# A change to a kernel

A Trainium2 kernel in Tile. Each change is traced through the code before it is run; then its result is given, and at the end why.

## The inputs

From the reference program:

~~~python
D_MODEL = 2048
BATCH = 1
SEQ = 256
DEPTH = 2
HEAD_DIM = 128
ROT_DIM = HEAD_DIM // 4
ROPE_THETA = 500000.0
NORM_EPS = 1e-6
D_FF = 4 * D_MODEL
D_PLE = 256
N_A_LAYERS = DEPTH // 2
N_B_LAYERS = DEPTH - N_A_LAYERS
QBLOCK = 128
NEG_INF = -1e30
FORCE_SCORE = 1e9
TINY = 1e-20
DILATED_GROUPS = ((128, 1), (512, 4), (2048, 16))
HEADS_PER_GROUP_A = D_MODEL // (2 * HEAD_DIM)
NSA_HEADS = D_MODEL // HEAD_DIM
NSA_KV_GROUPS = 4
CMP_LEN = 32
CMP_STRIDE = 16
CMP_HIDDEN = 2 * HEAD_DIM
SLC_LEN = 64
SLC_TOP_N = 16
WIN_LEN = 512
N_NSA_BRANCH = 3
kernel_name = "yoco_dilated_nsa_hybrid"
_drawn_inputs = setup_inputs
def setup_inputs(seed: int = 0) -> dict:
    key = jax.random.key(seed)
    ks = jax.random.split(key, 24)
    f32 = jnp.float32
    def nrm(k, shape, fan_in, scale=1.0):
        return jax.random.normal(k, shape, f32) * (scale * fan_in ** -0.5)
    def gain(k, shape):
        return 1.0 + 0.02 * jax.random.normal(k, shape, f32)
    GA = len(DILATED_GROUPS)
    a_in_cols = 3 * GA * HEADS_PER_GROUP_A * HEAD_DIM
    a_out_rows = HEADS_PER_GROUP_A * HEAD_DIM
    b_q_cols = NSA_HEADS * HEAD_DIM + N_NSA_BRANCH * NSA_HEADS
    kv_cols = 6 * NSA_KV_GROUPS * HEAD_DIM
    return {
        "x": jax.random.normal(ks[0], (BATCH, SEQ, D_MODEL), f32),
        "p": jax.random.normal(ks[1], (DEPTH, BATCH, SEQ, D_PLE), f32),
        "a_w_in": nrm(ks[2], (N_A_LAYERS, D_MODEL, a_in_cols), D_MODEL),
        "a_w_out": nrm(ks[3], (N_A_LAYERS, a_out_rows, D_MODEL), a_out_rows),
        "b_w_qg": nrm(ks[4], (N_B_LAYERS, D_MODEL, b_q_cols), D_MODEL),
        "b_w_out": nrm(ks[5], (N_B_LAYERS, NSA_HEADS * HEAD_DIM, D_MODEL), NSA_HEADS * HEAD_DIM),
        "kv_norm_g": gain(ks[6], (D_MODEL,)),
        "w_kv_shared": nrm(ks[7], (D_MODEL, kv_cols), D_MODEL),
        "cmp_pe_k": 0.1 * jax.random.normal(ks[8], (CMP_LEN, HEAD_DIM), f32),
        "cmp_w1_k": nrm(ks[9], (CMP_LEN * HEAD_DIM, CMP_HIDDEN), CMP_LEN * HEAD_DIM),
        "cmp_w2_k": nrm(ks[10], (CMP_HIDDEN, HEAD_DIM), CMP_HIDDEN, 2.0),
        "cmp_pe_v": 0.1 * jax.random.normal(ks[11], (CMP_LEN, HEAD_DIM), f32),
        "cmp_w1_v": nrm(ks[12], (CMP_LEN * HEAD_DIM, CMP_HIDDEN), CMP_LEN * HEAD_DIM),
        "cmp_w2_v": nrm(ks[13], (CMP_HIDDEN, HEAD_DIM), CMP_HIDDEN, 2.0),
        "attn_norm_g": gain(ks[14], (DEPTH, D_MODEL)),
        "mlp_norm_g": gain(ks[15], (DEPTH, D_MODEL)),
        "mlp_w1": nrm(ks[16], (DEPTH, D_MODEL, D_FF), D_MODEL),
        "mlp_w2": nrm(ks[17], (DEPTH, D_FF, D_MODEL), D_FF, 0.5),
        "ple_norm_g": gain(ks[18], (DEPTH, D_MODEL)),
        "ple_w_gate": nrm(ks[19], (DEPTH, D_MODEL, D_MODEL), D_MODEL),
        "ple_w_proj": nrm(ks[20], (DEPTH, D_PLE, D_MODEL), D_PLE, 0.5),
        "final_norm_g": gain(ks[21], (D_MODEL,)),
    }
def setup_inputs(seed=0):
    import zlib
    import numpy as np
    out = dict(_drawn_inputs(seed))
    spreads = {}
    factors = {'kv_norm_g': 6.148,
     'cmp_pe_k': 4.098,
     'attn_norm_g': 6.448,
     'mlp_norm_g': 3.634,
     'ple_norm_g': 64.0,
     'final_norm_g': 7.596,
     'cmp_pe_v': 8.0}
    for name, (base, spread) in spreads.items():
        noise = np.random.default_rng([zlib.crc32(name.encode()), seed]).standard_normal(out[name].shape)
        drawn = base * np.exp(spread * noise) if base else spread * noise
        out[name] = __import__('jax').numpy.asarray(drawn.astype(out[name].dtype))
    for name, factor in factors.items():
        out[name] = (out[name] * factor).astype(out[name].dtype)
    return out
~~~

## The kernel

This version passes the check below. Parts that the changes do not touch are left out, as marked.

~~~python
import math
from contextlib import ExitStack
import numpy as np
import concourse.bass as bass
import concourse.tile as tile
from concourse import mybir
from concourse._compat import with_exitstack
F32 = mybir.dt.float32
F32R = mybir.dt.float32r
AF = mybir.ActivationFunctionType
ALU = mybir.AluOpType
P = 128
D = 2048
T = 256
KT = D // P
# ... lines 16 to 22 left out
HB = 16
GB = 4
NFB = 4
CH = 1024
ROPE_SWAP = [(j + 16) % 32 for j in range(32)]
WARM_UP = 9
UNIT_AHEAD = (0, 1, 2, 4, 5)
# ... lines 30 to 35 stand in the diff
def halved(ap):
# ... lines 37 to 49 stand in the diff
        got, self.steps = self.steps, kept
        return got
    def advance(self):
        started, self.waiting = self.waiting, []
        going = []
        for g in self.active + started:
            try:
                (self.after if next(g) == "tensor" else going).append(g)
# ... lines 58 to 61 left out
        after, self.after = self.after, []
        for g in after:
            self.begin(g)
    def until(self, cond):
        for _ in range(100):
# ... lines 67 to 70 left out
        raise RuntimeError("a step waits for what no earlier step makes")
    def begin(self, g):
        try:
            next(g)
            self.active.append(g)
        except StopIteration:
            pass
# ... lines 78 to 83 stand in the diff
                g = fn()
                if g is not None:
                    self.begin(g)
                continue
            starting = at < KT // 2
            if starting:
# ... lines 90 to 105 stand in the diff
            self.finish_tensor()
            at += 1
        self.until(lambda: not self.active and not self.waiting)
@with_exitstack
def kernel_body(ctx: ExitStack, tc: tile.TileContext, a: dict, out: bass.AP):
    nc = tc.nc
    ctx.enter_context(tc.manual_schedule())
    prog = Program()
    const = ctx.enter_context(tc.tile_pool(name="const", bufs=1))
    xpool = ctx.enter_context(tc.tile_pool(name="x", bufs=1))
    stat = ctx.enter_context(tc.tile_pool(name="stat", bufs=2))
    tmp = ctx.enter_context(tc.tile_pool(name="tmp", bufs=2))
# ... lines 118 to 120 left out
    pspool = ctx.enter_context(tc.tile_pool(name="ps", bufs=1, space=bass.MemoryType.PSUM))
    cur = {}
    def open_pool(key):
        es = ExitStack()
        cur[key] = es.enter_context(tc.tile_pool(name=key, reuse_waits="tile", bufs=1))
        cur[key + "/es"] = es
    def close_pool(key):
        cur.pop(key)
        cur.pop(key + "/es").close()
    def bank():
        return pspool.tile([P, 512], F32, tag="mm", name="mm", bufs=4)
# ... lines 132 to 139 left out
    def banks2():
        return pspool.tile([P, 2, 512], F32, tag="at", name="at", bufs=2)
# ... lines 142 to 154 left out
    def gain(gi, k):
        return xg0[:, 2 * T + k:2 * T + k + 1] if gi == G_ATTN else gains[:, gi, k:k + 1]
    def load_x(j, order="xTA"):
        nc.sync.dma_start(xp[j], a[order][:, j * 2 * T:(j + 1) * 2 * T])
    def load(n, src):
        t = wpool.tile([P, CH], F32, tag="raw", name="raw", bufs=RAW_BUFS)
        for c in pieces(n) if n == 0 else [slice(0, CH)]:
            nc.sync.dma_start(t[:, c], src[:, c])
        if n < KT // 2 - 1:
            load_x(n + 1)
# ... lines 165 to 180 stand in the diff
                x_a0[1] = early[0]
        return lo
    early = []
    class Norm:
        def __init__(self):
            self.acc, self.n, self.done, self.r, self.col = None, 0, 0, None, None
        def square(self, k, eng=None):
            s = stat.tile([P, T], F32, tag="acc", name="acc") if self.n == 0 else \
                tmp.tile([P, T], F32, tag="sq", name="sq", bufs=3)
# ... lines 190 to 201 left out
        def column(self, parts, ps=None):
# ... lines 203 to 228 left out
        def factor(self, roped=False, rows=False):
# ... lines 230 to 244 left out
            if roped:
                yield
                self.rc = stat.tile([P, T], F32, tag="rc", name="rc", bufs=1)
                self.rs = stat.tile([32, T], F32, tag="rs", name="rs", bufs=1)
# ... lines 249 to 255 left out
    def split_hi(k, gi, eng=None):
# ... lines 257 to 265 left out
    def split_x(k, gi, to, eng=None):
# ... lines 267 to 269 left out
        to[k] = t
    def renorm(k, gi, to, norm):
# ... lines 272 to 274 left out
        split_lo(t, k, gi)
        to[k] = t
        norm.add(s)
    def have(acts, k):
        prog.until(lambda: acts[k] is not None)
        return acts[k]
    def mm_tiles(hi, lo, tiles, run=1):
        for n in range(0, len(tiles), run):
            for ps, col, rhs, first, last in tiles[n:n + run]:
                nc.tensor.matmul(ps, hi[:, col:col + P], rhs, start=first, stop=False)
# ... lines 285 to 293 stand in the diff
    def four_banks():
        parity[0] ^= 1
        if parity[0]:
            return [bank() for _ in range(4)]
        return [p[:, i, :] for p in (banks2(), banks2()) for i in range(2)]
    def delayed(g, n):
        for _ in range(n):
            yield
        yield from g
    def quad(src, nk, acts, done, hooks=None, single_ring=False, late=False, twos=()):
        st = []
        for c in range(nk // 2):
            def step(hi, lo, c=c):
                if c == 0:
                    st.extend([bank() for _ in range(4)] if single_ring else four_banks())
                for i in range(2):
                    have(acts, 2 * c + i)
                mm_tiles(hi, lo, [(st[f], i * 512 + f * P, acts[2 * c + i], 2 * c + i == 0, 2 * c + i == nk - 1)
                                  for f in range(4) for i in range(2)], 2 if c in twos else 1)
                if c < nk // 2 - 1:
                    return []
                return [delayed(done(f, st[f]), f // 2 if late else 0) for f in range(4)]
# ... lines 316 to 318 left out
    def single(src, acts, done, mid=(), ring=bank, twos=()):
        st = []
        for c in range(2):
            def step(hi, lo, c=c):
                if c == 0:
                    st.append(ring())
                tiles = []
                for i in range(8):
                    k = 8 * c + i
                    tiles.append((st[0], i * P, have(acts, k), k == 0, k == KT - 1))
                mm_tiles(hi, lo, tiles, 2 if c in twos else 1)
                return [done(st[0])] if c else []
            prog.chunk(src(c), step)
            if c == 0:
                for fn in mid:
                    prog.op(fn)
    def two_banks(mm):
        if mm:
# ... lines 337 to 342 stand in the diff
            def step(hi, lo, c=c):
                if c == 0:
                    if whole:
                        parity[0] ^= 1
                        st.extend([parity[0], two_banks(parity[0])])
                        st[:] = st[1] + st[:1]
                    else:
                        st.extend(two_banks(ring is bank))
                for i in range(2):
# ... lines 352 to 359 stand in the diff
                        nc.tensor.matmul(st[j], *parts[j][i], start=k == i == 0, stop=k == kt - 1 and i == 2)
                if c < kt // 2 - 1:
                    return []
                return [done(*st)] if whole else [done(j, st[j]) for j in range(2)]
            prog.chunk(src(c), step)
            for fn in (hooks or {}).get(c, ()):
                prog.op(fn)
    def to_head(ps, norm, dst, roped, mark, late=0, lo=None):
        t = sum_halves(ps)
        for _ in range(1 + late):
# ... lines 370 to 406 left out
    def taken_late(f, g, ops=()):
        both = [by_chunk(prog.collect(p)) for p in (f, g)]
        for c in range(0, KT // 2, 2):
            if c == KT // 2 - 2:
                for fn in ops:
                    prog.op(fn)
            for steps in both:
                prog.steps += steps[c] + steps[c + 1]
    def out_proj(src, nk, oT, gi, to, norm, hooks, twos, close):
        def normed(k):
            return renorm(k, gi, to, norm)
        def feature_done(f, ps):
            add_to_x(f, ps)
            yield
            yield from normed(f)
        def new(n):
            return cur["T"].tile([P, D // 2], F32, tag=n, name=n, bufs=1)
        def row_done(q, ps0, ps1, mm):
            y = new("y").rearrange("p (j c) -> p j c", j=2)
# ... lines 426 to 432 stand in the diff
        def chunks(q):
            return lambda c: src[q * (nk // 2) + c]
        quad(chunks(0), nk, oT, feature_done, hooks, True, True, twos)
        prog.op(lambda: parity.__setitem__(0, 1))
        for q in range(1, 4):
            token_major(chunks(q), oT, lambda *ps, q=q: row_done(q, *ps),
                        {2: [close, lambda: open_pool("T")]} if q == 1 else None, whole=True, kt=nk)
# ... lines 440 to 447 stand in the diff
        next(g)
        yield
        yield
        next(g, None)
        yield
        yield
        return w
# ... lines 455 to 459 left out
    def in_pairs(make, q):
        for n in (0, 2):
            gs = [make(4 * q + n + i) for i in range(2)]
            for g in gs:
                next(g)
            yield
            for g in gs:
                next(g, None)
# ... lines 468 to 497 stand in the diff
            if b == 0:
                y[q] = row_tile()
            for j, ps in enumerate((ps0, ps1)):
                if b:
                    nc.vector.tensor_add(y[q][:, j], ps, y[q][:, j])
                else:
                    nc.scalar.copy(y[q][:, j], ps)
# ... lines 505 to 537 stand in the diff
        return cur["h"].tile([P, 2, 512], F32, tag="y", name="y", bufs=4)
    def load_p(layer, to):
        for k in range(2):
            s = cur["h"].tile([P, T], F32, tag="ps", name="ps", bufs=1)
            nc.gpsimd.dma_start(s, a["pT"][layer][:, k * T:(k + 1) * T])
            t = cur["h"].tile([P, 2 * T], F32R, tag="pg", name="pg", bufs=2)
            yield
            yield from split_to(t, s)
            to[k] = t
    def ple(layer, pg, xg, norm, nxt, norm2, last):
# ... lines 548 to 550 left out
        def rows_done(q, ps0, ps1, mm):
            pj[q] = row_tile()
            for j, ps in enumerate((ps0, ps1)):
                nc.scalar.copy(pj[q][:, j], ps)
            return
            yield
        def gate_rows(q, ps0, ps1, mm):
            while norm.col is None:
                yield
            t = cur["j"].tile([P, 2, 512], F32, tag="t", name="t", bufs=1)
            for j, ps in enumerate((ps0, ps1)):
# ... lines 562 to 568 stand in the diff
            yield from in_pairs(squared if last or q < 2 else lambda k: renorm(k, G_KV, nxt, norm2), q)
        def squared(k):
            s = norm2.square(k)
            if last:
                nc.scalar.activation(x[k], x[k], AF.Identity, scale=gains[:, G_FIN, k:k + 1])
# ... lines 574 to 580 left out
        def last_quad(pt):
            kept, ps, xt = [], {}, {}
            halves = [slice(0, T), slice(T, 2 * T)]
            col = {}
            def row(j, k):
                hi, lo = kept[k // 2]
                xk, c = have(xg, k), slice(k % 2 * 512, k % 2 * 512 + 512)
                xh, xl = xk[:, j * P:(j + 1) * P], xk[:, T + j * P:T + (j + 1) * P]
                nc.tensor.matmul(ps[j], xh, hi[:, c], start=k == 0, stop=False)
                nc.tensor.matmul(ps[j], xl, hi[:, c], start=False, stop=False)
                nc.tensor.matmul(ps[j], xh, lo[:, c], start=False, stop=k == KT - 1)
# ... lines 592 to 595 left out
            def sums():
                prog.until(lambda: norm2.done == KT - 4)
                col["ps"] = banks2()
                norm2.column([norm2.acc], col["ps"][:, 1, :])
                for n in ("sv", "sz", "sy", "col"):
                    col[n] = stat.tile([P, 2], F32, tag=n, name=n, bufs=2 if n == "col" else 1)
                both = stat.tile([P, 4], F32, tag="sw", name="sw", bufs=1)
                col["sw"], col["ss"] = both[:, :2], both[:, 2:]
                nc.vector.tensor_scalar(col["sw"], col["ps"][:, 1, :2], 1.0 / D, EPS, op0=ALU.mult, op1=ALU.add)
# ... lines 605 to 616 left out
            def factor(j):
                s, w, v, z, y, r = (col[n][:, j:j + 1] for n in ("ss", "sw", "sv", "sz", "sy", "col"))
                nc.vector.scalar_tensor_tensor(v, s, 1.0 / D, w, op0=ALU.mult, op1=ALU.add)
                nc.vector.tensor_scalar_mul(v, v, 0.5)
                nc.vector.reciprocal(y, z)
                nc.vector.scalar_tensor_tensor(y, y, v, r, op0=ALU.mult, op1=ALU.add)
                nc.vector.reciprocal(r, y)
                return r
            def by_feature(n, rb):
# ... lines 626 to 628 left out
                o, src = outs[q], xp[n].rearrange("p (f t) -> p f t", f=2)[:, :, :P]
# ... lines 630 to 633 left out
            def finish():
# ... lines 635 to 645 left out
                nc.vector.scalar_tensor_tensor(o, xn, r, gain_row["row"], op0=ALU.mult, op1=ALU.mult)
# ... lines 647 to 652 left out
                turned = [turn(1, 0, banks2()[:, 0, :])] + [turn(1, q, bank()) for q in (1, 2)]
# ... lines 654 to 670 left out
                        nc.vector.scalar_tensor_tensor(o, xn, r, gain_row["row"], op0=ALU.mult, op1=ALU.mult)
# ... lines 672 to 675 left out
            for c in range(KT // 2):
                def step(hi, lo, c=c):
                    if c == 0:
                        ps[0], xt[0], ps[1], xt[1] = (bank() for _ in range(4))
                    kept.append((hi, lo))
                    for k in (2 * c, 2 * c + 1):
                        row(0, k)
                    if 0 < c < 4:
                        for k in (2 * c - 2, 2 * c - 1):
                            row(1, k)
                    if c == 5:
                        sums()
                    if c == KT // 2 - 1:
                        finish()
                    return []
                prog.chunk(a["w_gate"][layer * 32 + 24 + c], step)
        def gate_done(k, ps):
# ... lines 693 to 695 left out
            while norm.r is None:
                yield
            nc.vector.tensor_mul(t, t, norm.rb)
# ... lines 699 to 701 left out
            nc.vector.tensor_mul(t, t, pj[k])
            nc.vector.tensor_add(x[k], x[k], t)
            yield
# ... lines 705 to 711 stand in the diff
                pj[4 * q + f] = t
                return
                yield
            if q == 3 and last:
                pt = {}
                def pt_done(j, ps):
                    pt[j] = keep()
                    nc.scalar.copy(pt[j], ps)
# ... lines 720 to 730 left out
            hooks = {4: [lambda: norm.factor(rows=not last)]} if q == 0 else \
                {c: [lambda k=k: split_x(k, G_KV, nxt) for k in (2 * c, 2 * c + 1)] for c in range(4)} if q == 3 else {}
            if q < by_row:
# ... lines 734 to 736 left out
                if q == 1:
                    taken_late(*units)
                elif q:
# ... lines 740 to 742 left out
            quad(gate, KT, xg, lambda f, ps, q=q: gate_done(4 * q + f, ps), hooks)
    n_a0, n_m0, n_p0, n_b1, n_m1, n_p1, n_fin = (Norm() for _ in range(7))
    x_a0, x_m0, x_p0, x_kv, x_a1, x_m1, x_p1 = (new_x() for _ in range(7))
    def start0():
# ... lines 747 to 752 stand in the diff
        cur["mA"] = pa.tile([P, 2, 2 * T], F32, name="mA")
    def tables():
        nc.sync.dma_start(gains, a["gains"])
# ... lines 756 to 768 left out
        s = f32(cur["OA"].tile([P, 2 * T], F32R, tag="oT", name="oT", bufs=HA)) if j else total
# ... lines 770 to 779 left out
    def qk_done(h, i, ps):
# ... lines 781 to 788 left out
        yield from to_head(ps, n_a0, qk[h][:, s * T:(s + 1) * T] if i % 3 else None, True, mark,
                           lo=None if i % 3 else [split[h, i // 3][:, p] for p in range(2)])
    def v_done(u, j, ps):
# ... lines 792 to 797 left out
        v, col = va[u], n_a0.col[:, j:j + 1]
# ... lines 799 to 888 left out
        o = cur["OA"].tile([P, 2 * T], F32R, tag="oT", name="oT", bufs=HA)
# ... lines 890 to 893 left out
    def v_unit(u, hooks=None, ring=bank, first=False):
        token_major(lambda c: a["w_v"][u * 8 + c], x_a0, lambda j, ps: v_done(u, j, ps), hooks, ring, first=first)
    hooks = {c: [lambda k=k: start_x(k) for k in (2 * c + 2, 2 * c + 3)] for c in range(7)}
# ... lines 897 to 899 left out
    for h in range(HA):
# ... lines 901 to 917 left out
        elif u:
            v_unit(u)
    out_proj(a["w_oA"], HA, oT, G_MLP, x_m0, n_m0,
             {0: [lambda: a_pv(HA - 2, True)], 1: [lambda: a_pv(HA - 1, True)]}, (0, 2), lambda: close_pool("A"))
    def plain_rope():
        nc.sync.dma_start(ropeC, a["ropeC"])
# ... lines 924 to 930 stand in the diff
    kvt, zt = {}, {}
    def start1():
        while x_kv[KT - 1] is None or n_b1.r is None:
# ... lines 934 to 939 stand in the diff
            kvt["k", g] = k_tile()
        open_pool("B")
        pb = cur["B"]
# ... lines 943 to 973 left out
    KW = 16 + 2 * T
    def k_tile():
        return cur["O"].tile([P, 2 * KW + 32], F32R, tag="ko", name="ko", bufs=GB)
    def o_tile(h):
        if h == 0:
            return kvt["o0"]
        if h < HB // 2:
            return cur["O"].tile([P, 2 * T], F32R, tag="ob", name="ob", bufs=HB // 2)
        if h >= HB - 4:
            return xap.tile([P, 2 * T], F32R, tag="xa", name="xa")
        g, at = ((0, 0), (0, 2 * T), (1, 2 * T - 64), (2, 2 * T - 128))[h - HB // 2]
# ... lines 985 to 991 left out
    def raw_quad(n, i, hooks=None, twos=()):
        def done(f, ps):
            def mark():
                ready[n] = ready.get(n, 0) + 1
            yield from to_head(ps, n_b1, lambda: zt[n][:, f * T:(f + 1) * T], False, mark, f)
        quad(lambda c: a["w_kv"][i * 8 + c], KT, x_kv, done, hooks, twos=twos)
    def key_unit(n, i, which, at, hooks=None):
        def done(ps0, ps1, mm):
            while "zf" not in zt:
                yield
            w = yield from turned((ps0, ps1), lambda m: zt[at[m]])
            for g in range(GB):
# ... lines 1004 to 1010 stand in the diff
                nc.vector.tensor_mul(k4, src, c4)
                nc.vector.stream_shuffle(sh4, src[:32], ROPE_SWAP)
                nc.vector.tensor_mul(sh4, sh4, s4)
                nc.vector.tensor_add(k4[:32], k4[:32], sh4)
                yield
                t2 = k4.rearrange("p j a r -> p j (a r)")
                nc.scalar.copy(kt_blocks(g, 0, which), t2)
                yield
                nc.vector.tensor_sub(kt_blocks(g, 1, which), t2, f32(kt_blocks(g, 0, which)))
        token_major(lambda c: a["w_kv"][i * 8 + c], x_kv, done, hooks, whole=True)
    def value_unit(n, i, hooks=None):
        def done(j, ps):
            col = n_b1.col[:, j:j + 1]
            if (n, 0) not in kvt:
                value_tiles(n, cur["S"])
            if j:
                nc.scalar.activation(kvt[n, 1], ps, AF.Identity, scale=col)
            else:
                v = kvt[n, 0]
                nc.scalar.activation(v[:, 0], ps, AF.Identity, scale=col)
                yield
                nc.vector.scalar_tensor_tensor(v[:, 1], ps, col, f32(v[:, 0]), op0=ALU.mult, op1=ALU.subtract)
            ready[n, j] = True
        token_major(lambda c: a["w_kv"][i * 8 + c], x_kv, done, hooks, banks2)
    def z_group(n, b):
        prog.until(lambda: ready.get("r" + n) == GB)
        raw, pe, z = zt["r" + n], zt["pe_" + n], zt["z", b % 2]
        zf = zt["zf"][:, b % 2 * 480:(b % 2 + 1) * 480].rearrange("p (g n l) -> p g n l", g=GB, l=8)
        part = list(raw.ap[0])
# ... lines 1040 to 1051 left out
    def compress(n, ring, then):
        st = []
        for c in range(8):
            def step(hi, lo, c=c):
                b = c // 2
                prog.until(lambda: ("z", n, b) in ready)
                z = zt["z", b % 2]
                if c == 0:
                    st.append(ring()[:, :256])
                for i in range(4):
                    zl = z[:, 4 * (c % 2) + i].rearrange("p a g n -> p (a g n)")
                    cols = slice(i * 256, (i + 1) * 256)
                    nc.tensor.matmul(st[0], zl, hi[:, cols], start=c == 0 and i == 0, stop=False)
                    nc.tensor.matmul(st[0], zl, lo[:, cols], start=False, stop=c == 7 and i == 3)
                return [gelu(n, st[0])] if c == 7 else []
            prog.chunk(a["w_c1"][(0 if n == "k" else 8) + c], step)
            if c % 2 == 1:
                m, b = (n, c // 2 + 2) if c < 5 else (then, c // 2 - 2)
# ... lines 1070 to 1076 stand in the diff
            yield
        yield "tensor"
# ... lines 1079 to 1086 stand in the diff
        nc.vector.tensor_mul(t, y, t)
        yield
        nc.scalar.activation(t, t, AF.Tanh, scale=math.sqrt(2.0 / math.pi))
# ... lines 1090 to 1095 left out
        ps = bank()
# ... lines 1097 to 1110 left out
        ps = bank()
# ... lines 1112 to 1126 left out
        ps = bank()
# ... lines 1128 to 1136 left out
        ps = bank()
# ... lines 1138 to 1172 left out
    def gates(hi, lo):
        def go():
# ... lines 1175 to 1196 left out
            for j in range(2):
                nc.scalar.activation(kvt["gs"][:, j], ps[:, j * 64:(j + 1) * 64], AF.Sigmoid,
                                     scale=n_b1.col[:, j:j + 1])
# ... lines 1200 to 1219 left out
    def b_scores(h, ring=bank):
# ... lines 1221 to 1229 left out
        for qp, kp, go, end in ((0, 0, True, False), (1, 0, False, False), (0, 1, False, True)):
            q0, q1 = (q[:, qp * T + j * P:qp * T + (j + 1) * P] for j in range(2))
# ... lines 1232 to 1235 left out
        ps = cur["S"]
        p = ps.tile([P, 3 * T], F32, tag="p", name="p", bufs=2)
        nm = ps.tile([P, 6], F32, tag="nm", name="nm", bufs=3)
        sums = ps.tile([P, 3, 2], F32, tag="sums", name="sums", bufs=3)
# ... lines 1240 to 1243 left out
        parts = ((0, ce[:, :16], first[:, :16], kvt["mc"][:, 0, 0, :]),
# ... lines 1245 to 1249 left out
        for i, dst, src, mask in parts:
# ... lines 1251 to 1254 left out
        for i, dst, src, mask in parts:
# ... lines 1256 to 1279 left out
        for i, src in enumerate((p[:, :P], p[:, T:T + P], p[:, P:T], p[:, 2 * T:2 * T + P],
                                 p[:, T + P:2 * T], p[:, 2 * T + P:], f32(pc))):
# ... lines 1282 to 1294 left out
    pairs = {}
# ... lines 1296 to 1310 left out
    for h in range(HB):
        mid = [lambda h=h: b_pv(h - 4)] if h >= 4 else []
        if h >= 3:
            mid.append(lambda h=h: b_transpose(h - 3))
# ... lines 1315 to 1318 left out
    hooks = {0: [lambda: b_pv(HB - 4, True), lambda: b_transpose(HB - 3)],
             1: [lambda: b_scores(HB - 1, banks2)],
             2: [lambda: b_pv(HB - 3, True), lambda: b_transpose(HB - 2)],
# ... lines 1322 to 1337 stand in the diff
def _feature_major(v):
    k = v.shape[1]
    return v.T.reshape(k // P, P, -1).transpose(1, 0, 2).reshape(P, -1)
def _order():
    return np.arange(T).reshape(T // 4, 2, 2).transpose(1, 0, 2).ravel()
def _tables():
    f = np.float32
    inv = f(500000.0) ** (-np.arange(16, dtype=f) * f(2.0 / 32))
    t = np.arange(T)
# ... lines 1347 to 1352 left out
    order = _order()
# ... lines 1354 to 1361 left out
    halves = [slice(j * P, (j + 1) * P) for j in range(2)]
# ... lines 1363 to 1370 left out
def _layout(i):
# ... lines 1372 to 1374 left out
    a["pT"] = np.stack([_feature_major(i["p"][l, 0]) for l in range(2)])
    gains = [i["attn_norm_g"][0], i["attn_norm_g"][1], i["mlp_norm_g"][0], i["mlp_norm_g"][1],
             i["ple_norm_g"][0], i["ple_norm_g"][1], i["kv_norm_g"], i["final_norm_g"]]
    a["gains"] = np.stack([g.reshape(KT, P).T for g in gains], 1)
    a["xg0"] = np.concatenate([a["xTA"][:, :2 * T], a["gains"][:, G_ATTN]], 1)
    w = i["a_w_in"][0].reshape(D, 3, NGA, HA, DH)
    a["w_qk"] = _singles(w[:, :2].transpose(0, 3, 1, 2, 4).reshape(D, -1))
    v = w[:, 2]
# ... lines 1383 to 1389 stand in the diff
    a["w_proj"] = np.concatenate([_quads(i["ple_w_proj"][l]) for l in range(2)])
    a["w_kv"] = _quads(i["w_kv_shared"])
    qg = i["b_w_qg"][0]
    a["w_q"] = _singles(qg[:, :HB * DH])
    gate = np.concatenate([qg[:, HB * DH:], np.zeros((D, 64 - 3 * HB), np.float32)], 1)
    a["w_g"] = gate.reshape(KT, P, 64).transpose(1, 0, 2).reshape(P, CH)
    a["w_oB"] = _quads(i["b_w_out"][0])
    a["w_c1"] = np.concatenate([i[n].reshape(8, 4, P, 256).transpose(0, 2, 1, 3).reshape(8, P, CH)
# ... lines 1398 to 1419 left out
~~~

## The check

Each version is built for the chip and then run in the instruction-level simulator with its race detector on. The run must end, and the outputs must be finite and agree with the reference within bounds. A version can fail by a data race, a semaphore race, a deadlock, NaN or inf, wrong values, a read of memory that it has not written, or a refusal by the build. The simulator fills memory that was never written with NaN and refuses most reads of bytes that still belong to an earlier tile. Tile gives a tile its slot at its first write; tiles of one tag take their slots in the order in which the code first writes them, while other ready work may be reordered; a deadlock over slots is found when the kernel is built.

## Change 1, to the kernel above

~~~diff
--- before.py
+++ after.py
@@ -30,6 +30,7 @@
 DMA_AHEAD = 7
 SPLIT_AHEAD = 3
 RAW_BUFS, HI_BUFS, LO_BUFS = 4, 6, 5
+MIXED = (2, 5)
 G_ATTN, G_MLP, G_PLE, G_KV, G_FIN = 0, 2, 4, 6, 7
 def f32(ap):
     return ap.bitcast(F32)
@@ -37,13 +38,16 @@
     return ap.rearrange("p (h a s) -> p a h s", h=2, s=2)
 def plain(ap):
     return ap.rearrange("p (a h s) -> p a h s", h=2, s=2)
+class Part:
+    def __init__(self, src=None, make=None, cols=None, held=0):
+        self.src, self.make, self.cols, self.held = src, make, cols, held
 class Program:
     def __init__(self):
         self.steps, self.active, self.waiting, self.after = [], [], [], []
     def op(self, fn):
         self.steps.append((None, fn))
     def chunk(self, src, fn):
-        self.steps.append((src, fn))
+        self.steps.append((src if isinstance(src, Part) else Part(src), fn))
     def collect(self, fn):
         kept, self.steps = self.steps, []
         fn()
@@ -78,6 +82,7 @@
     def run(self, load, copy, sub):
         srcs = [s for s, _ in self.steps if s is not None]
         raw, hi, lo = {}, {}, {}
+        held = []
         loaded = at = copied = subbed = 0
         for src, fn in self.steps:
             if src is None:
@@ -90,16 +95,22 @@
                 self.advance()
             ahead = max(0, min(SPLIT_AHEAD, at - KT // 2 + 2))
             while loaded < len(srcs) and loaded <= at + DMA_AHEAD:
-                if loaded >= RAW_BUFS and loaded - RAW_BUFS >= subbed:
-                    break
-                raw[loaded] = load(loaded, srcs[loaded])
+                if srcs[loaded].make is None:
+                    if len(held) >= RAW_BUFS and held[-RAW_BUFS] >= subbed:
+                        break
+                    raw[loaded] = load(loaded, srcs[loaded].src)
+                    held.append(loaded + srcs[loaded].held)
                 loaded += 1
             while copied < loaded and copied <= at + ahead + (ahead > 0):
-                hi[copied] = copy(copied, raw[copied])
+                if srcs[copied].make is not None:
+                    raw[copied] = srcs[copied].make(raw, copied)
+                hi[copied] = copy(copied, raw[copied], srcs[copied].cols)
                 copied += 1
             while subbed < copied and subbed <= at + ahead:
-                lo[subbed] = sub(subbed, raw.pop(subbed), hi[subbed])
+                lo[subbed] = sub(subbed, raw[subbed], hi[subbed], srcs[subbed].cols)
                 subbed += 1
+            for n in [n for n in raw if n + srcs[n].held < subbed]:
+                del raw[n]
             if not starting:
                 self.advance()
             self.waiting += fn(hi.pop(at), lo.pop(at)) or []
@@ -165,16 +176,16 @@
         return t
     def pieces(n):
         return [slice(0, CH // 2), slice(CH // 2, CH)] if n < 2 else [slice(0, CH)]
-    def copy(n, t):
+    def copy(n, t, cols):
         hi = wpool.tile([P, CH], F32R, tag="hi", name="whi", bufs=HI_BUFS)
-        for i, c in enumerate(pieces(n)):
+        for i, c in enumerate(pieces(n) if cols is None else [cols]):
             nc.scalar.copy(hi[:, c], t[:, c])
             if n == i == 0:
                 early.append(split_hi(1, G_ATTN))
         return hi
-    def sub(n, t, hi):
+    def sub(n, t, hi, cols):
         lo = wpool.tile([P, CH], F32R, tag="lo", name="wlo", bufs=LO_BUFS)
-        for i, c in enumerate(pieces(n)):
+        for i, c in enumerate(pieces(n) if cols is None else [cols]):
             nc.vector.tensor_sub(lo[:, c], t[:, c], f32(hi)[:, c])
             if n == i == 0:
                 split_lo(early[0], 1, G_ATTN)
@@ -285,9 +296,9 @@
             for ps, col, rhs, first, last in tiles[n:n + run]:
                 nc.tensor.matmul(ps[:, :T], lo[:, col:col + P], rhs[:, :T], start=False, stop=last)
     def sum_halves(ps):
-        s = tmp.tile([P, T], F32, tag="es", name="es", bufs=4)
+        s = cur["E"].tile([P, T], F32, tag="es", name="es", bufs=4)
         nc.scalar.copy(s, ps[:, :T])
-        t = tmp.tile([P, T], F32, tag="et", name="et", bufs=7)
+        t = cur["E"].tile([P, T], F32, tag="et", name="et", bufs=7)
         nc.vector.tensor_add(t, ps[:, T:], s)
         return t
     parity = [0]
@@ -337,6 +348,104 @@
             return [bank(), bank()]
         b = banks2()
         return [b[:, 0, :], b[:, 1, :]]
+    def by_token(xg, j):
+        hi, lo = xg if isinstance(xg, tuple) else (xg[:, :T], xg[:, T:])
+        return hi[:, j * P:(j + 1) * P], lo[:, j * P:(j + 1) * P]
+    def terms(xh, xl, wh, wl):
+        return [(xh, wh), (xl, wh), (xh, wl)]
+    def pair_major(src, order, acts, forms, sums, done, hooks=None):
+        c_banks, aux = [None, None], {}
+        touched = {}
+        uses = {"q0": [("c", 0, 0), ("c", 0, 1)], "q1": [("c", 1, 0), ("c", 1, 1)],
+                "a": ["P1", ("c", 1, 0)], "b": [("c", 0, 0)], "t": ["Q5", "Q7"], "u": ["R6", ("c", 0, 1)]}
+        items = [it for o in order for it in
+                 ([(f"q{o[0]}", o[1])] if len(o) == 2 else [(n, o[0]) for n in "abtu"])]
+        last = {}
+        for n, (kind, c) in enumerate(items):
+            for b in uses[kind]:
+                last[b] = n
+        at_end = {j: max(last["c", j, 0], last["c", j, 1]) for j in range(2)}
+        aux_end = max([last[b] for b in ("P1", "Q5", "Q7", "R6") if b in last], default=None)
+        def bank_of(b):
+            if isinstance(b, tuple):
+                if c_banks[b[1]] is None:
+                    c_banks[b[1]] = banks2()
+                return c_banks[b[1]][:, b[2], :]
+            if b not in aux:
+                aux[b] = bank()
+            return aux[b]
+        def product(n, b, w, hi, lo, xh, xl, end=True):
+            wh, wl = hi[:, w * 512:(w + 1) * 512], lo[:, w * 512:(w + 1) * 512]
+            ps = bank_of(b)
+            for i, (x_, w_) in enumerate(terms(xh, xl, wh, wl)):
+                nc.tensor.matmul(ps, x_, w_, start=b not in touched, stop=end and last[b] == n and i == 2)
+                touched[b] = True
+        def step(n, kind, c):
+            def go(hi, lo):
+                if kind[0] == "q":
+                    j = int(kind[1])
+                    for i in range(2):
+                        for h in range(2):
+                            product(n, ("c", j, h), i, hi, lo, *by_token(have(acts, 2 * c + i), h), end=i == 1)
+                else:
+                    f = have(forms, c)
+                    form = lambda i: (f[:, 0, i * P:(i + 1) * P], f[:, 1, i * P:(i + 1) * P])
+                    x1, x2 = acts[2 * c], acts[2 * c + 1]
+                    if kind == "a":
+                        product(n, "P1", 0, hi, lo, *by_token(x1, 0))
+                        product(n, ("c", 1, 0), 1, hi, lo, *form(3))
+                    elif kind == "b":
+                        product(n, ("c", 0, 0), 1, hi, lo, *by_token(x2, 0))
+                    elif kind == "t":
+                        product(n, "Q5", 0, hi, lo, *form(0))
+                        product(n, "Q7", 1, hi, lo, *form(1))
+                    else:
+                        product(n, "R6", 0, hi, lo, *form(2))
+                        product(n, ("c", 0, 1), 1, hi, lo, *by_token(x2, 1))
+                ends = []
+                if n == aux_end:
+                    ends.append(sums(aux))
+                for j in range(2):
+                    if n == at_end[j]:
+                        ends.append(done(j, c_banks[j]))
+                return ends
+            return go
+        def make_t(raw, n):
+            t = cur["z"].tile([P, CH], F32, tag="ts", name="ts", bufs=1)
+            a, b = raw[n - 2], raw[n - 1]
+            halves = lambda v: v.rearrange("p (i n) -> p i n", i=2)
+            nc.vector.tensor_add(halves(t), halves(a), b[:, None, :512].to_broadcast([P, 2, 512]))
+            return t
+        def make_u(raw, n):
+            a, b, t = raw[n - 3], raw[n - 2], raw[n - 1]
+            nc.vector.tensor_add(b[:, :512], t[:, :512], a[:, 512:])
+            nc.vector.tensor_add(b[:, 512:], b[:, :512], b[:, 512:])
+            return b
+        for n, (kind, c) in enumerate(items):
+            part = Part(src(int(kind[1]), c)) if kind[0] == "q" else \
+                {"a": lambda: Part(src(0, c), held=3), "b": lambda: Part(src(1, c), cols=slice(512, CH), held=2),
+                 "t": lambda: Part(make=make_t, held=1), "u": lambda: Part(make=make_u)}[kind]()
+            prog.chunk(part, step(n, kind, c))
+            for fn in (hooks or {}).get(n, ()):
+                prog.op(fn)
+    def x_forms(k, gi, to):
+        u = [tmp.tile([P, T], F32, tag="sq", name="sq", bufs=3) for _ in range(3)]
+        for i in range(2):
+            nc.scalar.activation(u[i], x[k + i], AF.Identity, scale=gain(gi, k + i))
+        yield
+        a, b, s = u
+        nc.vector.tensor_sub(s[:, :P], a[:, P:], b[:, P:])
+        nc.vector.tensor_sub(s[:, P:], a[:, :P], a[:, P:])
+        nc.vector.tensor_sub(a[:, :P], a[:, :P], s[:, :P])
+        nc.vector.tensor_sub(b[:, :P], b[:, :P], a[:, :P])
+        f = cur["z"].tile([P, 2, 2 * T], F32R, tag="xf", name="xf", bufs=2)
+        parts = ((slice(0, T), s), (slice(T, T + P), a[:, :P]), (slice(T + P, 2 * T), b[:, :P]))
+        for c, v in parts:
+            nc.scalar.copy(f[:, 0, c], v)
+        yield
+        for c, v in parts:
+            nc.vector.tensor_sub(f[:, 1, c], v, f32(f[:, 0, c]))
+        to[k // 2] = f
     def token_major(src, acts, done, hooks=None, ring=bank, whole=False, kt=KT, first=False):
         st = []
         for c in range(kt // 2):
@@ -352,8 +461,7 @@
                     k = 2 * c + i
                     xg = have(acts, k)
                     wh, wl = hi[:, i * 512:(i + 1) * 512], lo[:, i * 512:(i + 1) * 512]
-                    parts = [[(xg[:, p + j * P:p + (j + 1) * P], w) for p, w in ((T, wh), (0, wh), (0, wl))]
-                             for j in range(2)]
+                    parts = [terms(*by_token(xg, j), wh, wl) for j in range(2)]
                     order = [(j, i) for i in range(3) for j in range(2)] if first and k < 2 else \
                         [(j, i) for j in range(2) for i in range(3)]
                     for j, i in order:
@@ -426,7 +534,7 @@
             for j, ps in enumerate((ps0, ps1)):
                 nc.scalar.copy(y[:, j], ps)
             yield
-            w = yield from turned(in_halves(y), new)
+            w = yield from turned(y, new)
             add_turned(q, w)
             yield
             yield from in_pairs(normed, q)
@@ -440,8 +548,11 @@
     def turned(src, new):
         z = new("z")
         z5 = z.rearrange("p (b i j r) -> p j i b r", b=4, i=4, j=2)
-        for j in range(2):
-            nc.vector.transpose(z5[:, j], src[j].rearrange("p (i b s) -> p i b s", b=4, s=32))
+        if isinstance(src, (list, tuple)):
+            for j in range(2):
+                nc.vector.transpose(z5[:, j], src[j].rearrange("p (i b s) -> p i b s", b=4, s=32))
+        else:
+            nc.vector.transpose(z5, src.rearrange("p j (i b s) -> p j i b s", b=4, s=32))
         yield
         w = new("w").rearrange("p (a n) -> p a n", a=4)
         g = bounce(z, "dU", w)
@@ -468,30 +579,58 @@
     def mlp(layer, xg, norm, to, norm2, opening):
         y = [None] * 4
         hid = [[None] * 16 for _ in range(NFB)]
+        forms = [None] * (KT // 2)
         def new(n):
-            return cur["z" if n == "t" else "h"].tile([P, D // 2], F32, tag=n, name=n, bufs=1)
+            return cur["h"].tile([P, D // 2], F32, tag=n, name=n, bufs=1)
+        def row():
+            return cur["z"].tile([P, 2, 512], F32, tag="t", name="t", bufs=2)
         def second(n):
-            return new("t") if n == "z" and hid[-1][-1] else flat(row_tile())
-        def up(b, q, ps0, ps1, mm):
+            return flat(row()) if n == "z" and hid[-1][-1] else flat(row_tile())
+        def up(b, q, t):
+            nc.scalar.activation(t, t, AF.Square)
+            yield
+            yield
+            w = yield from turned(t, second if b == 0 and q == 1 else new)
+            w4 = w.rearrange("p a (n i j r) -> p n a (i j) r", n=2, i=2, r=32)
+            for n in range(2):
+                h = cur["z"].tile([P, 2, 2, T], F32R, tag="h", name="h", bufs=8)
+                h5 = h.rearrange("p c i (j a r) -> p c a (i j) r", j=2, r=32)
+                nc.scalar.copy(h5[:, 0], w4[:, n])
+                yield
+                nc.vector.tensor_sub(h5[:, 1], w4[:, n], f32(h5[:, 0]))
+                for i in range(2):
+                    hid[b][4 * q + 2 * n + i] = (h[:, 0, i], h[:, 1, i])
+        def up_plain(b, q, ps0, ps1, mm):
             while norm.col is None:
                 yield
-            t = new("t")
+            t = row()
             for j, ps in enumerate((ps0, ps1)):
-                nc.scalar.activation(t[:, j * 512:(j + 1) * 512], ps, AF.Relu, scale=norm.col[:, j:j + 1])
-            nc.scalar.activation(t, t, AF.Square)
-            yield
-            yield
-            w = yield from turned(in_halves(t.rearrange("p (j c) -> p j c", j=2)), second if b == 0 and q == 1 else new)
-            w4 = w.rearrange("p a (i j r) -> p i j a r", j=2, r=32)
-            for n in (0, 2):
-                hs = [cur["z"].tile([P, 2 * T], F32R, tag="h", name="h", bufs=20)
-                      .rearrange("p (c j a r) -> p c j a r", c=2, j=2, r=32) for _ in range(2)]
-                for i, h3 in enumerate(hs):
-                    nc.scalar.copy(h3[:, 0], w4[:, n + i])
+                nc.scalar.activation(t[:, j], ps, AF.Relu, scale=norm.col[:, j:j + 1])
+            yield from up(b, q, t)
+        def up_mixed(b, q):
+            ts = []
+            def sums(aux):
+                s, o = row(), row()
+                nc.scalar.copy(s[:, 0], aux["P1"])
                 yield
-                for i, h3 in enumerate(hs):
-                    nc.vector.tensor_sub(h3[:, 1], w4[:, n + i], f32(h3[:, 0]))
-                    hid[b][4 * q + n + i] = h3.rearrange("p c j a r -> p (c j a r)")
+                nc.vector.tensor_sub(s[:, 1], aux["R6"], s[:, 0])
+                nc.vector.tensor_add(o[:, 0], aux["Q5"], s[:, 1])
+                nc.vector.tensor_sub(s[:, 1], aux["Q7"], s[:, 1])
+                nc.vector.tensor_sub(o[:, 1], o[:, 0], aux["Q7"])
+                ts.extend((s, o))
+            def done(i, ps):
+                while not ts:
+                    yield
+                t = ts[i]
+                nc.vector.tensor_add(t, ps, t)
+                for j in range(2):
+                    nc.scalar.activation(t[:, j], t[:, j], AF.Relu, scale=norm.col[:, j:j + 1])
+                yield from up(b, q + i, t)
+            plain_ = [c for c in range(KT // 2) if c not in MIXED]
+            c0, c1, c2, c3, c4, c5 = plain_
+            order = [(0, c0), (0, c1), MIXED[:1], (0, c2), (1, c0), (0, c3), MIXED[1:], (0, c4), (0, c5)] + \
+                [(1, c) for c in plain_[1:]]
+            pair_major(lambda i, c: a["w1"][layer * 128 + (b * 4 + q + i) * 8 + c], order, xg, forms, sums, done)
         def normed(k):
             return renorm(k, G_PLE + layer, to, norm2)
         def down(b, q, ps0, ps1, mm):
@@ -505,33 +644,31 @@
             if b < NFB - 1:
                 return
             yield
-            w = yield from turned(in_halves(y[q]), second if q == 1 else new)
+            w = yield from turned(y[q], second if q == 1 else new)
             add_turned(q, w)
             yield
             yield from in_pairs(normed, q)
         def chunks(w, b, q):
             return lambda c: a[w][layer * 128 + (b * 4 + q) * 8 + c]
-        def ups(b, q):
-            token_major(chunks("w1", b, q), xg, lambda *ps: up(b, q, *ps),
-                        {4: [lambda: norm.factor(rows=True)]} if b == q == 0 else None, whole=True)
+        def ups(b, q, hooks=None):
+            token_major(chunks("w1", b, q), xg, lambda *ps: up_plain(b, q, *ps), hooks, whole=True)
         def downs(b, q):
             token_major(chunks("w2", b, q), hid[b], lambda *ps: down(b, q, *ps), whole=True)
-        taken_late(lambda: ups(0, 0), lambda: ups(0, 1), opening)
-        ups(0, 2)
-        ups(0, 3)
-        for b in range(1, NFB):
-            ups(b, 0)
-            for q in range(4):
-                downs(b - 1, q)
-            for q in range(1, 4):
-                ups(b, q)
-        taken_late(lambda: downs(NFB - 1, 0), lambda: downs(NFB - 1, 1))
-        downs(NFB - 1, 2)
-        downs(NFB - 1, 3)
+        taken_late(lambda: ups(0, 0, {4: [lambda: norm.factor(rows=True)]}), lambda: ups(0, 1), opening)
+        def all_forms():
+            for c in MIXED:
+                yield from x_forms(2 * c, G_MLP + layer, forms)
+                yield
+        prog.op(all_forms)
+        for b in range(NFB):
+            for q in range(0, 4, 2):
+                if b or q:
+                    up_mixed(b, q)
+            taken_late(lambda: downs(b, 0), lambda: downs(b, 1))
+            downs(b, 2)
+            downs(b, 3)
         prog.op(lambda: close_pool("z"))
         prog.op(lambda: open_pool("j"))
-    def in_halves(t):
-        return [t[:, j] for j in range(2)]
     def flat(t):
         return t.rearrange("p j c -> p (j c)")
     def row_tile():
@@ -562,7 +699,7 @@
                 nc.scalar.activation(t[:, j], ps, AF.Sigmoid, scale=norm.col[:, j:j + 1])
             yield
             nc.vector.tensor_mul(t, t, pj[q])
-            w = yield from turned(in_halves(t), lambda n: flat(row_tile()) if q == 1 else
+            w = yield from turned(t, lambda n: flat(row_tile()) if q == 1 else
                                   cur["h"].tile([P, D // 2], F32, tag=n, name=n, bufs=1))
             add_turned(q, w)
             yield
@@ -705,7 +842,7 @@
             yield from squared(k)
         for q in range(4):
             def proj_done(f, ps, q=q):
-                s = tmp.tile([P, T], F32, tag="es", name="es", bufs=4)
+                s = cur["E"].tile([P, T], F32, tag="es", name="es", bufs=4)
                 nc.scalar.copy(s, ps[:, :T])
                 t = cur["j"].tile([P, T], F32, tag="pj", name="pj", bufs=8)
                 nc.vector.tensor_add(t, ps[:, T:], s)
@@ -747,6 +884,7 @@
         ps = bank()
         for _ in range(WARM_UP):
             nc.tensor.matmul(ps[:, :P], ones, ones, start=True, stop=True)
+        open_pool("E")
         open_pool("OA")
         open_pool("A")
         pa = cur["A"]
@@ -924,7 +1062,7 @@
         nc.sync.dma_start(ropeS, a["ropeS"])
     prog.op(plain_rope)
     p0, p1 = [None] * 2, [None] * 2
-    opening = [lambda: close_pool("T"), lambda: close_pool("OA"), lambda: open_pool("h"),
+    opening = [lambda: close_pool("T"), lambda: close_pool("OA"), lambda: close_pool("E"), lambda: open_pool("h"),
                lambda: open_pool("z"), lambda: load_p(0, p0)]
     mlp(0, x_m0, n_m0, x_p0, n_p0, opening)
     ple(0, p0, x_p0, n_p0, x_kv, n_b1, False)
@@ -934,6 +1072,7 @@
             yield
         close_pool("j")
         close_pool("h")
+        open_pool("E")
         open_pool("O")
         kvt["o0"] = cur["O"].tile([P, 2 * T], F32R, tag="ob", name="ob", bufs=HB // 2)
         for g in range(GB):
@@ -1004,7 +1143,7 @@
                 while n_b1.r is None:
                     yield
                 k4, c4, s4 = (v.rearrange("p (j a r) -> p j a r", j=2, a=4) for v in
-                              (tmp.tile([P, T], F32, tag="et", name="et", bufs=7), n_b1.rc, n_b1.rs))
+                              (cur["E"].tile([P, T], F32, tag="et", name="et", bufs=7), n_b1.rc, n_b1.rs))
                 src = w.rearrange("p a (g j r) -> p g j a r", j=2, r=32)[:, g]
                 sh = tmp.tile([32, T], F32, tag="rsh", name="rsh", bufs=2)
                 sh4 = sh.rearrange("p (j a r) -> p j a r", j=2, a=4)
@@ -1070,7 +1209,7 @@
                 if m:
                     prog.op(lambda m=m, b=b: z_group(m, b))
     def gelu(n, ps):
-        s = tmp.tile([P, T], F32, tag="et", name="et", bufs=7)
+        s = cur["E"].tile([P, T], F32, tag="et", name="et", bufs=7)
         nc.scalar.copy(s, ps)
         yield
         if n == "k":
@@ -1079,8 +1218,8 @@
         y = bank()[:64, :256]
         nc.tensor.matmul(y, pair, s, start=True, stop=True)
         yield
-        t = tmp.tile([64, T], F32, tag="et", name="et", bufs=7)
-        u = tmp.tile([64, T], F32, tag="et", name="et", bufs=7)
+        t = cur["E"].tile([64, T], F32, tag="et", name="et", bufs=7)
+        u = cur["E"].tile([64, T], F32, tag="et", name="et", bufs=7)
         nc.scalar.activation(t, y, AF.Square)
         yield
         nc.vector.tensor_scalar(t, t, 0.044715, 1.0, op0=ALU.mult, op1=ALU.add)
@@ -1322,16 +1461,24 @@
              4: [lambda: b_pv(HB - 2, True), lambda: b_transpose(HB - 1)],
              5: [lambda: b_pv(HB - 1, True)]}
     out_proj(a["w_oB"], HB, oB, G_MLP + 1, x_m1, n_m1, hooks, (), lambda: (close_pool("S"), close_pool("B")) and None)
-    opening = [lambda: close_pool("T"), lambda: close_pool("O"), lambda: open_pool("h"),
+    opening = [lambda: close_pool("T"), lambda: close_pool("O"), lambda: close_pool("E"), lambda: open_pool("h"),
                lambda: open_pool("z"), lambda: load_p(1, p1)]
     mlp(1, x_m1, n_m1, x_p1, n_p1, opening)
+    prog.op(lambda: open_pool("E"))
     ple(1, p1, x_p1, n_p1, None, n_fin, True)
     prog.run(load, copy, sub)
+    close_pool("E")
     close_pool("j")
     close_pool("h")
 def _quads(w):
     k, n = w.shape
     return w.reshape(k // 256, 2, P, n // 512, 512).transpose(3, 0, 2, 1, 4).reshape(-1, P, CH)
+def _mixed(w, pairs):
+    v = w.reshape(-1, KT // 2, P, 2, 512)
+    for q in pairs:
+        for c in MIXED:
+            v[q:q + 2, c, :, 1] = v[q:q + 2, c, :, 1][::-1].copy()
+    return w
 def _singles(w):
     n = w.shape[1] // P
     return w.reshape(2, 8, P, n, P).transpose(3, 0, 2, 1, 4).reshape(-1, P, CH)
@@ -1383,7 +1530,7 @@
     a["w_v"] = _quads(np.concatenate([t.reshape(D, -1) for h in (0, 4) for t in
                                       (v[:, 0, h:h + 4], v[:, 1:, h:h + 4].transpose(0, 2, 1, 3))], 1))
     a["w_oA"] = _quads(i["a_w_out"][0])
-    a["w1"] = np.concatenate([_quads(i["mlp_w1"][l]) for l in range(2)])
+    a["w1"] = np.concatenate([_mixed(_quads(i["mlp_w1"][l]), range(2, 16, 2)) for l in range(2)])
     a["w2"] = np.concatenate([_quads(i["mlp_w2"][l, b * D:(b + 1) * D]) for l in range(2) for b in range(NFB)])
     a["w_gate"] = np.concatenate([_quads(i["ple_w_gate"][l]) for l in range(2)])
     a["g_last"] = np.broadcast_to(i["final_norm_g"][D - 512:], (P, 512))
~~~

### Trace

1. Hunks in order.
 - `MIXED`, `Part`, `run`: raw tiles can be held longer or made from other raws; `copy`/`sub` take `cols`.
 - `sum_halves`, `k4`, `gelu`, `proj_done`: tags `es`, `et` move from `tmp` to pool "E".
 - `pair_major`, `x_forms`, `make_t`, `make_u`: a seven-product 2x2 scheme; PSUM rings `at` (2x2 banks) and `mm` (4); tags `ts`, `xf`, `sq`.
 - `turned`: one transpose over both halves.
 - `mlp`: `t` bufs 2, `h` 8 tiles of two features, new unit order.
 - `open_pool`/`close_pool("E")`; `_mixed` permutes `w1` in DRAM.

2. Host layout. `v[q:q+2, c, :, 1]` is reversed for pairs q = 2, 4, ..., 14. Chunk q holds [B11 | B22] and chunk q+1 holds [B12 | B21]. `_quads` reshapes a transposed array, which copies, so `v` is a writable view of `w`. Pair 0 stays plain, matching `if b or q` and the plain `ups(0, 0)`, `ups(0, 1)`.

3. Do the seven products give the right sums? `make_t`: t = [B11+B12 | B22+B12]. `make_u`: b = [B11+B12+B22 | that + B21]. With a, c, d for A11, A21, A22, the forms are c-d, a-c, a-c+d and A12-a+c-d.
 - Column 0, half 0: P1 + A12·B21. Right.
 - Column 0, half 1: P1+Q7-R6 = cB11 - d(B11+B12+B22); adding A22·u1 leaves cB11 + dB21. Right.
 - Column 1, half 0: Q5+R6-P1 = aB12+(a-c+d)B22; adding form 3 times B22 leaves aB12+A12B22. Right.
 - Column 1, half 1: subtracting Q7 leaves cB12+dB22. Right.
 `sums` writes these in that order: s = (P1, Q7-(R6-P1)), o = (Q5+R6-P1, that - Q7). The in-place order in `x_forms` reads each half before overwriting it.

4. Can `make_u` overwrite `b` before `sub` of `b` has read it? With `ahead` 3, iteration `at` copies item at+4 after subs through at+2. Item u at n is therefore made when n-2, which is b, has been subbed. This needs one copy per iteration, so load stalls matter. A pair has 20 items: 0, 1, a2 b3 t4 u5, 6, 7, 8, a9 b10 t11 u12, 13..19. Item 8 reuses a2's slot, held to 5: `held[-4] >= subbed` lets it load at iteration 3, and its copy comes at 4. Item 9 waits for b3 (3+2 = 5) and also loads at 3. Item 15 waits for a9 (12), loads at 10, copy at 11. No stall, so the write after read keeps program order and Tile adds the wait.

5. The dictionary: `raw[n-3]` must exist for u. a is deleted only when n+3 < subbed, after u is subbed; t has held=1. `ts` has one slot; t4's readers end with u5, before t11. For b, `cols` writes only 512:1024 of hi and lo, and kind "b" uses w=1 only: no unwritten read.

6. PSUM flags. Each bank is cleared once through `b not in touched`; all its columns belong to one group. The Trainium skill's PSUM page says a start clears the bank's bits over the written quadrants; no second group opens in a bank here. For q kinds `end=i == 1` puts stop on the last matmul. At most 4 `mm` plus 4 `at` banks are used.

7. Slots of `at`. Step 0 takes c_banks[0], step 2 ("a") takes c_banks[1]. Before the first mixed pair the older `at` tile belongs to the out-projection and the newer to `ups(0, 1)`: parity is set to 1, rows q=1..3 give 0, 1, 0, then ups give 1, 0. The newer is read by `up_plain` when `norm.col` exists. `have(xg, 15)` already passed in chunk 7 of `ups(0, 0)`, about five advances before step 2. The body of `factor` is left out, so its exact count of yields stays open. Between later mixed pairs, done(0) comes after item 14 and done(1) after item 19, and `tensor_add(t, ps, t)` reads at the first advance once `ts` is filled, which happens about item 14. These slots are freed in time. `downs(b, 3)` reads its banks at its first advance, before the next step 2.

8. Tags `t`, `h`, `z`, `w`. `sums` at item 12 takes both `t` slots; the previous pair's second tile is transposed a few advances after item 19. `h` holds 8 tiles for 16 features; the next block's first write follows every `downs(b, ...)` matmul. `z`/`w` have one slot: done(0) and done(1) start five advances apart. The first w is last read near advance 9; the second w is loaded at about 5+5 = 10 if the left-out bounce fills it in its second part. `sq`: three tiles per `x_forms`, all of one norm's squares added before, since `norm.add(s)` follows `to[k] = t` without a yield.

9. `h5` and `w4`: i stride 256 and j stride 128 merge to (i j); w4 splits the 256 columns as n, i, j, r. Feature 4q+2n+i matches the old n+i. `by_token` accepts the tuple.

10. Transpose: `z5` has free steps j 32, i 64, b 256, r 1, so four free dimensions. The SBUF page of the Trainium skill gives an operand a 4-D tensor layout of step/count pairs besides the channel count, so four fit. The skill does not name the transpose's own limit. Each 32-block still goes to the place the two halves gave it.

11. Pool E. Open order E, OA, A; close order A, T, OA, E. Then h, z, j; `start1` closes j, h and opens E, O, B, C; `start_heads` closes C and opens S; later S, B, T, O, E close. Before the last `ple`, E opens over j and closes first. All nest. Could layer 0's `ple` reach `proj_done` without E? Every feature of `x_kv` must come from row units plus `split_x`, since `gate_done` only squares, so layer 0 goes by rows. Could `to_head` run before `start1`? `key_unit` carries the guard `"zf" not in zt`; the unit order is left out.

12. Space: pool z goes from 20·2+4 = 44 KiB to 32+8+4+8 = 52 KiB, while es and et give back 11 KiB in that phase. Growth is negative.

13. The algebra, held tiles and pool nesting close. The riskiest new access is `make_u` writing into `b`, closed by `subbed <= at + ahead` trailing the copies by one. What stays open is the factor's yield count against c_banks[1] and the builder's view of the wider transpose. The forecast is a pass.

Verdict before the run: it passes the check (chance of passing: 70 in 100).

### Result

The version passed the check. It also gave the right result on a Trainium2 chip.

## Why change 1 passed

A near version deadlocked:

~~~text
DeadlockException: Deadlock detected!
Tile sq_4990 (needed by I-4993, InstActivation from kernel.py::434) is waiting for a slot of tag 'sq' (without tag= or offset=, a tile's tag is its name) of pool 'tmp' (bufs=3); all of that tag's slots are held by sq_4984, sq_4985, sq_4989.
Tile raw_5078 (needed by I-5079, InstDMACopy from kernel.py::173) is waiting for a slot of tag 'raw' (without tag= or offset=, a tile's tag is its name) of pool 'w' (bufs=4); all of that tag's slots are held by raw_4903, raw_4922, raw_4965, raw_4994.
If the tiles on a line above must be live at the same time, raise bufs= for their tag or give some of them another tag.
[cut]
~~~

From that version to this one:

~~~diff
--- before.py
+++ after.py
@@ -656,6 +656,9 @@
             token_major(chunks("w2", b, q), hid[b], lambda *ps: down(b, q, *ps), whole=True)
         taken_late(lambda: ups(0, 0, {4: [lambda: norm.factor(rows=True)]}), lambda: ups(0, 1), opening)
-        for c in MIXED:
-            prog.op(lambda c=c: x_forms(2 * c, G_MLP + layer, forms))
+        def all_forms():
+            for c in MIXED:
+                yield from x_forms(2 * c, G_MLP + layer, forms)
+                yield
+        prog.op(all_forms)
         for b in range(NFB):
             for q in range(0, 4, 2):
~~~

The easiest place to break is the `sq` ring, three slots in `tmp`. In `x_forms`, `u` names three tiles, but only two are written before the first `yield` (`nc.scalar.activation(u[i], x[k + i], ...)`). The third, `s`, is first written after it.

The near version queued one op per entry of `MIXED`, and `begin` runs each to its first yield. The code order of first writes was then two tiles of the first call, two of the second, and only afterwards the first call's `s`. The message matches: `sq_4984`, `sq_4985` and `sq_4989` hold the slots and `sq_4990` waits at an InstActivation. Likely the first two belong to the first call and the others to the second. The first pair can only be released after work that uses `s`, which comes later in the order. The rule, from the statement of the check, is that tiles of one tag are first written in code order. The `raw` line is likely a knock-on.

In the passing version `all_forms` runs `yield from x_forms(...)` to its end before the next entry. The second call's activations therefore follow `nc.vector.tensor_sub(f[:, 1, c], v, f32(f[:, 0, c]))`, the last read of the first call's tiles, and three slots suffice. The deadlock was found while building, so the near version gave no program.

The trace in hindsight. The algebra of steps 2 and 3 and the held-tile timing of step 4 recount correctly: 20 items, item 15 loaded at 10. Step 12's 44 against 52 KiB, with 11 KiB given back, also holds.

The real risk got one clause in step 8, "three tiles per `x_forms`". That is true, but the yield before `s` and the order of the two calls were not traced, and `all_forms` was never named. The pass therefore rested on other checks.

The result settles step 10's wider transpose, and step 7's bank timing to the extent that the build and both runs ended well. Step 7 rested on the left-out body of `factor`, step 8 on the left-out bounce, step 11 partly on left-out unit order.

To carry over. When a generator first-writes some tiles of a tag before a yield and another after it, check whether a second instance can start in between: here two calls write four `sq` tiles before the first call's third, with `bufs=3`.
